# A change to a kernel

A Trainium2 kernel in Tile. Each change is traced through the code before it is run; then its result is given, and at the end why.

## The inputs

From the reference program:

~~~python
D_MODEL = 1024
BATCH = 1
SEQ = 1024
DEPTH = 1
PLE_DIM = 256
POOL_GROUPS = 4
POOL_WIDTH = D_MODEL // 2
POOL_GROUP_DIM = POOL_WIDTH // POOL_GROUPS
POOL_WINDOWS = (2, 4, 8, 16)
MAX_WINDOW = 16
LRU_WIDTH = D_MODEL
LRU_HEADS = 8
LRU_HEAD_DIM = LRU_WIDTH // LRU_HEADS
CONV_WIDTH = 4
LRU_C = 8.0
N_BRANCHES = 2
D_FF = ((8 * D_MODEL // 3 + 255) // 256) * 256
RMS_EPS = 1e-6
IN_COLS = POOL_WIDTH + 2 * LRU_WIDTH + N_BRANCHES * D_MODEL
kernel_name = "hybrid_pool_rglru_gated_block"
_drawn_inputs = setup_inputs
def setup_inputs(seed: int = 0) -> dict:
    key = jax.random.key(seed)
    ks = jax.random.split(key, 32)
    f32 = jnp.float32
    nrm = lambda k, shape, fan_in: jax.random.normal(k, shape, f32) * (fan_in ** -0.5)
    gain = lambda k, shape: 1.0 + 0.02 * jax.random.normal(k, shape, f32)
    small = lambda k, shape: 0.02 * jax.random.normal(k, shape, f32)
    u = jax.random.uniform(ks[14], (DEPTH, LRU_WIDTH), f32, 0.9, 0.999)
    s = u ** (1.0 / LRU_C)
    lru_lambda = jnp.log(s) - jnp.log1p(-s)
    return {
        "x": jax.random.normal(ks[0], (BATCH, SEQ, D_MODEL), f32),
        "p": jax.random.normal(ks[1], (DEPTH, BATCH, SEQ, PLE_DIM), f32),
        "norm1_g": gain(ks[2], (DEPTH, D_MODEL)),
        "w_in": nrm(ks[3], (DEPTH, D_MODEL, IN_COLS), D_MODEL),
        "b_gate": small(ks[4], (DEPTH, N_BRANCHES, D_MODEL)),
        "pool_w": nrm(ks[5], (DEPTH, POOL_GROUPS, POOL_GROUP_DIM, POOL_GROUP_DIM), POOL_GROUP_DIM),
        "pool_scale": 1.0 + 0.1 * jax.random.normal(ks[6], (DEPTH, POOL_WIDTH), f32),
        "pool_proj": nrm(ks[7], (DEPTH, POOL_WIDTH, D_MODEL), POOL_WIDTH),
        "conv_w": nrm(ks[8], (DEPTH, CONV_WIDTH, LRU_WIDTH), CONV_WIDTH),
        "conv_b": small(ks[9], (DEPTH, LRU_WIDTH)),
        "w_rg": nrm(ks[10], (DEPTH, LRU_HEADS, LRU_HEAD_DIM, LRU_HEAD_DIM), LRU_HEAD_DIM),
        "b_rg": small(ks[11], (DEPTH, LRU_HEADS, LRU_HEAD_DIM)),
        "w_ig": nrm(ks[12], (DEPTH, LRU_HEADS, LRU_HEAD_DIM, LRU_HEAD_DIM), LRU_HEAD_DIM),
        "b_ig": small(ks[13], (DEPTH, LRU_HEADS, LRU_HEAD_DIM)),
        "lru_lambda": lru_lambda,
        "lru_proj": nrm(ks[15], (DEPTH, LRU_WIDTH, D_MODEL), LRU_WIDTH),
        "w_out": nrm(ks[16], (DEPTH, D_MODEL, D_MODEL), D_MODEL),
        "norm2_g": gain(ks[17], (DEPTH, D_MODEL)),
        "w_ffn_in": nrm(ks[18], (DEPTH, D_MODEL, 2 * D_FF), D_MODEL),
        "w_ffn_out": nrm(ks[19], (DEPTH, D_FF, D_MODEL), D_FF),
        "ple_norm_g": gain(ks[20], (DEPTH, D_MODEL)),
        "w_ple_gate": nrm(ks[21], (DEPTH, D_MODEL, D_MODEL), D_MODEL),
        "w_ple_proj": nrm(ks[22], (DEPTH, PLE_DIM, D_MODEL), PLE_DIM),
        "final_g": gain(ks[23], (D_MODEL,)),
    }
def setup_inputs(seed=0):
    import zlib
    import numpy as np
    out = dict(_drawn_inputs(seed))
    spreads = {}
    factors = {'norm1_g': 5.045,
     'b_gate': 8.0,
     'b_rg': 8.0,
     'b_ig': 8.0,
     'norm2_g': 4.582,
     'ple_norm_g': 8.0,
     'final_g': 2.904}
    for name, (base, spread) in spreads.items():
        noise = np.random.default_rng([zlib.crc32(name.encode()), seed]).standard_normal(out[name].shape)
        drawn = base * np.exp(spread * noise) if base else spread * noise
        out[name] = __import__('jax').numpy.asarray(drawn.astype(out[name].dtype))
    for name, factor in factors.items():
        out[name] = (out[name] * factor).astype(out[name].dtype)
    return out
~~~

## The kernel

This version passes the check below. Parts that the changes do not touch are left out, as marked.

~~~python
from collections import deque
from contextlib import ExitStack
import concourse.bass as bass
import concourse.tile as tile
from concourse import mybir
from concourse._compat import with_exitstack
F32 = mybir.dt.float32
BF16 = mybir.dt.bfloat16
F32R = mybir.dt.float32r
AF = mybir.ActivationFunctionType
ALU = mybir.AluOpType
ET = mybir.EngineType
P = 128
D = 1024
T = 1024
H = 512
KD = D // P
DFF = 2816
NJ = DFF // P
PLE = 256
KP = PLE // P
NG = 4
NH = 8
EPS = 1e-6
LRU_C = 8.0
# ... lines 26 to 34 stand in the diff
PRODUCT = {1: ("A11", "B11", "A"), 2: ("A12", "B21", "B"), 3: ("S4", "B22", "C"),
           4: ("A22", "T4", "A"), 5: ("S1", "T1", "C"), 6: ("S2", "T2", "A"), 7: ("S3", "T3", "A")}
# ... lines 37 to 42 stand in the diff
    nc = tc.nc
    act, dve, pool, pe = nc.scalar, nc.vector, nc.gpsimd, nc.tensor
    cp = ctx.enter_context(tc.tile_pool(name="cp", bufs=1))
    ap_ = ctx.enter_context(tc.tile_pool(name="ap", bufs=1))
    dp = ctx.enter_context(tc.tile_pool(name="dp", bufs=1, space=bass.MemoryType.DRAM))
    pp = ctx.enter_context(tc.tile_pool(name="pp", bufs=8, space=bass.MemoryType.PSUM))
    ctx.enter_context(tc.manual_schedule(engines={ET.PE, ET.SP, ET.DVE, ET.Activation, ET.Pool}))
    def at(name, dt=F32):
        return ap_.tile([P, T], dt, name=name, tag="a", bufs=NA)
    def ps():
        return pp.tile([P, H], F32, name="ps", tag="ps")
    def spill(name):
        return dp.tile([P, T], F32, name=name, tag=name)
    LOW, HIGH = slice(0, H), slice(H, T)
# ... lines 57 to 59 left out
    for _ in range(NWARM):
# ... lines 61 to 71 left out
    def col(base, i):
        return cv[:, base + i:base + i + 1]
    def hi(op, x):
        act.copy(op[:, :x.shape[1]], x)
    def lo(op, x):
        n = x.shape[1]
        dve.tensor_tensor(op[:, H:H + n], x, op[:, :n].bitcast(F32), ALU.subtract)
    def split(x, name):
        ops = at(name, F32R), at(name, F32R)
        for op, s in zip(ops, (LOW, HIGH)):
            hi(op, x[:, s])
        for op, s in zip(ops, (LOW, HIGH)):
            lo(op, x[:, s])
        return ops
    def split_scaled(x, scale, name):
        ops = at(name, F32R), at(name, F32R)
        for op, s in zip(ops, (LOW, HIGH)):
            act.activation(op[:, :H], x[:, s], AF.Copy, scale=scale)
        for op, s in zip(ops, (LOW, HIGH)):
            dve.scalar_tensor_tensor(op[:, H:], x[:, s], scale, op[:, :H].bitcast(F32), ALU.mult,
                                     ALU.subtract)
        return ops
    class Raw:
        def __init__(self, src):
            self.src, self.tile = src, None
        def load(self):
            if self.tile is None:
                n = self.src.shape[-1]
                self.tile = at("wr")
                nc.sync.dma_start(self.tile[:, :n], self.src)
    class Direct:
        def __init__(self, raw, a, b):
            self.raw, self.a, self.b = raw, a, b
        def load(self):
            self.raw.load()
        def first(self):
            self.x = self.raw.tile[:, self.a:self.b]
            self.op = at("w", F32R)
            hi(self.op, self.x)
        def second(self):
            lo(self.op, self.x)
            del self.x
# ... lines 114 to 129 stand in the diff
                dve.tensor_sub(s2, s1, a11)
                return s2
            if "s34" not in self.s:
# ... lines 133 to 142 stand in the diff
        def load(self):
            if self.name in ("A11", "A12"):
                self.pair.r1.load()
            else:
                self.pair.r2.load()
        def first(self):
            self.x = self.pair.sum_of(self.name)
            self.op = at("w", F32R)
            hi(self.op, self.x)
        def second(self):
            lo(self.op, self.x)
            del self.x
    def mm3(bank, wop, c, xop, first, last, more=False):
        a, b = wop[:, c * P:(c + 1) * P], wop[:, H + c * P:H + (c + 1) * P]
        pe.matmul(bank, a, xop[:, :H], start=first, stop=False, skip_group_check=more)
        pe.matmul(bank, a, xop[:, H:], start=False, stop=False, skip_group_check=more)
        pe.matmul(bank, b, xop[:, :H], start=False, stop=last, skip_group_check=more)
    def mm6(banks, wop, c, xops, first, last):
        a, b = wop[:, c * P:(c + 1) * P], wop[:, H + c * P:H + (c + 1) * P]
        for w, s, f, e in ((a, LOW, first, False), (a, HIGH, False, False), (b, LOW, False, last)):
# ... lines 163 to 181 stand in the diff
    units = []
    inserted = deque()
    def drive():
        wseq, place = [], {}
        for u in units:
            for w in u.wops:
                if id(w) not in place:
                    place[id(w)] = len(wseq)
                    wseq.append(w)
        loaded = made = done = 0
        at_w = 0
        before = None
        def after():
# ... lines 195 to 238 stand in the diff
        else:
            sq = at("sq")
            act.activation(sq, x, AF.Square)
            dve.tensor_add(ss, ss, sq)
    class Rstd:
        def __init__(self, ss, t0=0, t1=T):
            self.ss, self.t0, self.t1, self.n = ss, t0, t1, (t1 - t0) // P
        def sums(self, last=None):
            n = self.n
            m = ps()
            for i in range(n):
                t = self.t0 + i * P
                pe.matmul(m[:, i:i + 1], self.ss[:, t:t + P], mean, start=True, stop=last is None)
# ... lines 252 to 263 left out
        def spread(self, r=None, keep=True):
            r = self.r if r is None else r
            rep = at("rstd") if keep else None
            for b in range(0, self.n, 4):
                bank = ps()
                n = min(4, self.n - b)
                for i in range(n):
                    pe.matmul(bank[:, i * P:(i + 1) * P],
                              r[:, b + i:b + i + 1].broadcast_to([P, P]), ident, start=True, stop=True)
                if not keep:
                    return bank
                act.copy(rep[:, self.t0 + b * P:self.t0 + (b + n) * P], bank[:, :n * P])
            return rep
    class Acts:
        def __init__(self):
            self.op = {}
            self.a, self.b, self.t12 = {}, {}, {}
        def put(self, k, name, x):
            op = at("x" + name, F32R)
            hi(op, x)
            self.op[name, k] = op
            return op, x
        def top(self, k, x):
# ... lines 287 to 322 stand in the diff
        def unit(i, q):
            wname, xname, bname = PRODUCT[q]
            w = Sum(ws[i], wname)
            def emit():
                if (i, bname) not in banks:
# ... lines 328 to 335 stand in the diff
                    outs[i] = out_of(i)
                outs[i](q, banks[i, bname])
# ... lines 338 to 347 stand in the diff
    class Plain:
        def __init__(self, then1, then2):
            self.then = then1, then2
            self.z, self.left = None, {2, 3}
        def __call__(self, q, bank):
            if self.z is None:
                self.z = at("z"), at("z")
            self.left.discard(q)
            z1, z2 = self.z
            if q == 1:
                act.copy(z1[:, LOW], bank)
            elif q == 2:
                dve.tensor_add(z1[:, LOW], z1[:, LOW], bank)
            elif q == 6:
                act.copy(z1[:, HIGH], bank)
            elif q == 3:
                dve.tensor_add(z1[:, HIGH], z1[:, HIGH], bank)
            elif q == 5:
                act.copy(z2[:, HIGH], bank)
            elif q == 7:
                dve.tensor_add(z2[:, HIGH], z2[:, HIGH], bank)
            else:
                act.copy(z2[:, LOW], bank)
                self.then[1](z2)
            if q in (2, 3) and not self.left:
# ... lines 373 to 426 stand in the diff
                xa.top(k, xk[k])
            elif name == "B21":
# ... lines 429 to 434 stand in the diff
        lam = cv[:, C_LAM:C_LAM + NH]
# ... lines 436 to 442 stand in the diff
        pool.tensor_scalar(acc, s2, 1.0 / 17, 1.0 / 15, ALU.mult, ALU.add)
        for q in (13, 11, 9, 7, 5, 3, 1):
            pool.tensor_mul(acc, acc, s2)
            pool.tensor_scalar(acc, acc, 1.0 / q, None, ALU.add)
        pool.tensor_mul(acc, acc, s_)
        pool.tensor_scalar(mx, lam, -1.0, 0.0, ALU.mult, ALU.max)
        pool.tensor_add(acc, acc, acc)
        pool.tensor_add(acc, acc, mx)
        pool.tensor_scalar(nsp, acc, -LRU_C, None, ALU.mult)
        pool.tensor_scalar(psp, acc, LRU_C, None, ALU.mult)
        yield 0.4
    gl_spill = [spill(f"gl{c}") for c in range(NH)]
    y_spill = [spill(f"y{c}") for c in range(NH)]
# ... lines 456 to 466 stand in the diff
                                     ALU.mult, ALU.add)
            yield 1.3
        w = at("wrgo", F32R)
        xo = at("xc0", F32R), at("xc1", F32R)
# ... lines 471 to 481 stand in the diff
            def emit():
                banks.extend((ps(), ps()))
                for i in (0, 1):
                    mm3(banks[i], w, i, xo[h], True, True)
            def post():
                s = (LOW, HIGH)[h]
                act.activation(r[:, s], banks[0], AF.Sigmoid, bias=col(C_BR, c))
                act.activation(ig[:, s], banks[1], AF.Sigmoid, bias=col(C_BI, c))
# ... lines 490 to 516 stand in the diff
        yield 2.3
        dve.tensor_mul(ig, ig, gl)
        yield 1.2
        nc.sync.dma_start(y_spill[c], ig)
# ... lines 521 to 526 stand in the diff
        cur = z
        for i in range(gi + 1):
            d = 1 << i
            nxt = at("ws")
            pool.tensor_copy(nxt[:, :d], cur[:, :d])
            dve.tensor_add(nxt[:, d:], cur[:, d:], cur[:, :T - d])
            cur = nxt
            yield 1.3
        dve.tensor_mul(cur[:, :w], cur[:, :w], icnt[:, :w])
        dve.tensor_sub(cur[:, :w], cur[:, :w], z[:, :w])
        dve.scalar_tensor_tensor(cur[:, w:], cur[:, w:], 1.0 / w, z[:, w:], ALU.mult, ALU.subtract)
        yield 1.6
        wo = at("wpo", F32R)
        xo = at("pl0", F32R), at("pl1", F32R)
# ... lines 541 to 547 stand in the diff
        yield 1.6
        banks = []
        mx_ = at("mx")
        def emit():
            banks.extend((ps(), ps()))
            mm6(banks, wo, 0, xo, True, True)
        def post():
            for b, s in zip(banks, (LOW, HIGH)):
                act.activation(mx_[:, s], b, AF.Copy, scale=col(C_PS, gi))
            nc.sync.dma_start(m_spill[gi], mx_)
            have.add(("mx", gi))
        inserted.append(Unit([], emit, post))
        yield 0.5
    ZP, ZL, ZG, ZS = 0, 4, 12, 20
# ... lines 562 to 567 stand in the diff
            act.activation(z, z, AF.Gelu_apprx_tanh)
            nc.sync.dma_start(gl_spill[i - ZG], z)
            have.add(("gl", i - ZG))
        def gate(z):
            act.activation(z, z, AF.Sigmoid, bias=col(C_BG, i - ZS))
            nc.sync.dma_start(g_spill[i - ZS], z)
        return gate if i >= ZS else gelu if i >= ZG else lru if i >= ZL else pool_
    zs = []
    rest = [(ZP, ZP + 1), (ZP + 2, ZP + 3)] + [(ZS + i, ZS + i + 1) for i in range(0, 16, 2)]
    for c in range(0, NH, 2):
        zs += [(ZL + c, ZL + c + 1), (ZG + c, ZG + c + 1)] + rest[:2]
# ... lines 579 to 586 stand in the diff
            banks = {}
            parts = [(a, min(a + 4, nk)) for a in range(0, nk, 4)]
            for a, b in parts:
                w = Direct(raws, a * P, b * P)
                def emit(m=m, w=w, a=a, b=b, banks=banks):
                    if a == 0:
                        banks[m] = ps(), ps()
                    xs = xs_of()
                    for k in range(a, b):
                        mm6(banks[m], w.op, k - a, xs[k], k == 0, k == nk - 1)
                def post(m=m, b=b, banks=banks):
                    if b == nk:
                        done(m, banks[m])
                def before(m=m, a=a):
                    if pre is not None:
                        pre(m, a)
                units.append(Unit([w], emit, post, before, us=1.36 * (b - a)))
    mixed, ys = {}, {}
    t0 = {}
    gate_of = {}
    def load_gate(i):
        gate_of[i] = at("g")
        nc.sync.dma_start(gate_of[i], g_spill[i])
# ... lines 610 to 637 stand in the diff
            load_gate(m + 1)
    def done_pproj(m, banks):
        g = gate_of.pop(m)
        for b, s in zip(banks, (LOW, HIGH)):
            dve.tensor_mul(g[:, s], g[:, s], b)
        t0[m] = g
    plain([w_pproj[m] for m in range(KD)], NG, lambda: mixed, done_pproj, pre_pproj)
# ... lines 645 to 653 stand in the diff
        g = gate_of.pop(8 + m)
        for b, s in zip(banks, (LOW, HIGH)):
            dve.tensor_mul(g[:, s], g[:, s], b)
        dve.tensor_add(g, g, t0.pop(m))
        ms[m] = split(g, "m")
    plain([w_lru[m] for m in range(KD)], KD, lambda: ys, done_lru, pre_lru)
    h_spill = [spill(f"h{m}") for m in range(KD)]
    va = Acts()
    xr = {}
    def load_xr(m):
        xr[m] = at("xr")
        nc.sync.dma_start(xr[m], xT[m])
# ... lines 666 to 689 left out
    plain([w_out[m] for m in range(KD)], KD, lambda: ms, done_out, pre_out)
    f_spill = [spill(f"f{j}") for j in range(NJ)]
    def pre_fin(name):
        if name == "B11":
            if "pre" in state:
                return
            state["pre"] = True
        elif name != "T1":
            va.make(name)
        if name == "B21":
            state["norm2"].sums()
            n2 = state["norm2"]
            ratio = cp.tile([P, 8], F32, name="ratio")
# ... lines 703 to 713 stand in the diff
            g, u = self.g, self.u
            if q == 1:
                act.copy(g[:, LOW], bank)
            elif q == 2:
                dve.tensor_add(g[:, LOW], g[:, LOW], bank)
            elif q == 6:
                act.copy(g[:, HIGH], bank)
            elif q == 3:
                dve.tensor_add(g[:, HIGH], g[:, HIGH], bank)
            elif q == 5:
                act.copy(u[:, HIGH], bank)
            elif q == 7:
# ... lines 726 to 778 stand in the diff
        nc.sync.dma_start(es[m], e_spill[m])
    def ple_gate(m, s, bank, ss, last=False):
        hm = hs[m][:, s]
        g = state["gp"] = at("pg")
        g = g[:, :H]
        dve.tensor_mul(g, bank, state["rstd3"][:, s])
# ... lines 785 to 788 left out
        if m == 0:
            act.activation(ss[:, s], hm, AF.Square)
# ... lines 791 to 823 left out
    plain([w_pg[m] for m in range(KD - NHOLD)], KD, lambda: v2, done_pg, pre_pg)
# ... lines 825 to 829 left out
    for p, s in enumerate((LOW, HIGH)):
        for m in range(KD - NHOLD, KD):
            bank = []
            def emit(p=p, m=m, bank=bank):
                bank.append(ps())
                for k in range(KD):
                    if p == 1 and m == KD - NHOLD and k == 5:
                        halves[0] = Rstd(state["ss4"], 0, H)
                        halves[0].sums()
                    mm3(bank[0], tails[m][k // 4].op, k % 4, v2[k][p], k == 0, k == KD - 1)
                if p == 1 and m == KD - NHOLD:
                    rep = halves[0].spread(keep=False)
                    todo.extend((rep, i, LOW) for i in range(KD))
            def post(p=p, m=m, s=s, bank=bank):
                end = p == 1 and m == KD - 1
                sq = ple_gate(m, s, bank[0], state["ss4"], end)
                if not end:
                    some()
                    return
                while todo:
                    some()
                n4 = Rstd(state["ss4"], H, T)
                n4.sums(sq)
                rep = n4.spread(keep=False)
                for i in range(KD):
                    store(rep, i, HIGH)
            def pre(p=p, m=m):
# ... lines 857 to 860 left out
def kernel(**inputs):
# ... lines 862 to 865 left out
    def cols(v):
        return v.reshape(-1, P).T
    def tiles(w):
        k, m = w.shape
        return np.ascontiguousarray(
            w.reshape(k // P, P, m // P, P).transpose(2, 1, 0, 3)).reshape(m // P, P, k)
    vec = np.concatenate([
        cols(a["norm1_g"][0]), cols(a["b_gate"][0].reshape(-1)), cols(a["pool_scale"][0]),
# ... lines 874 to 879 stand in the diff
        "vec": vec,
        "w_in": tiles(a["w_in"][0]),
        "w_rgig": np.concatenate([a["w_rg"][0], a["w_ig"][0]], axis=2),
        "w_pool": a["pool_w"][0].transpose(1, 0, 2).reshape(P, NG * P),
        "w_pproj": tiles(a["pool_proj"][0]),
# ... lines 885 to 891 stand in the diff
    arrays = {k: np.ascontiguousarray(v) for k, v in arrays.items()}
    nc = bacc.Bacc("TRN2", target_bir_lowering=False, num_devices=1)
    args = [nc.dram_tensor(k, v.shape, F32, kind="ExternalInput").ap() for k, v in arrays.items()]
    args.append(nc.dram_tensor("outT", (KD, P, T), F32, kind="ExternalOutput").ap())
# ... lines 896 to 899 left out
    return np.ascontiguousarray(got.reshape(D, T).T).reshape(1, T, D)
~~~

## The check

Each version is built for the chip and then run in the instruction-level simulator with its race detector on. The run must end, and the outputs must be finite and agree with the reference within bounds. A version can fail by a data race, a semaphore race, a deadlock, NaN or inf, wrong values, a read of memory that it has not written, or a refusal by the build. The simulator fills memory that was never written with NaN and refuses most reads of bytes that still belong to an earlier tile. Tile gives a tile its slot at its first write; tiles of one tag take their slots in the order in which the code first writes them, while other ready work may be reordered; a deadlock over slots is found when the kernel is built.

## Change 1, to the kernel above

~~~diff
--- before.py
+++ after.py
@@ -26,9 +26,10 @@
 NA = 51
 NWARM = 10
 NHOLD = 4
-CHUNKS = ((0, 8), (8, 16), (16, 22))
+CHUNKS = ((0, 4), (4, 8), (8, 11))
 AHEAD = 2
-LOADS = 5
+LOADS = 4
+RATE = 0.5
 C_G1, C_BG, C_PS, C_CW, C_CB, C_BR, C_BI, C_LAM, C_G2, C_G3, C_GF = (
     0, 8, 24, 28, 60, 68, 76, 84, 92, 100, 108)
 NCONST = 116
@@ -37,6 +38,7 @@
 class Unit:
     def __init__(self, wops, emit, post=None, pre=None, us=2.7):
         self.wops, self.emit, self.post, self.pre, self.us = wops, emit, post, pre, us
+        self.ahead, self.loads = AHEAD, LOADS
 @with_exitstack
 def hybrid_block(ctx: ExitStack, tc: tile.TileContext, xT, pT, vec, w_in, w_rgig, w_pool,
                  w_pproj, w_lru, w_out, w_fin, w_fout, w_pg, w_pp, outT):
@@ -114,16 +116,19 @@
     class PairOf:
         def __init__(self, src1, src2):
             self.r1, self.r2, self.s = Raw(src1), Raw(src2), {}
+            self.n = src1.shape[-1] // 2
         def sum_of(self, name):
-            a11, a12 = self.r1.tile[:, LOW], self.r1.tile[:, HIGH]
-            a21, a22 = self.r2.tile[:, LOW], self.r2.tile[:, HIGH]
+            n = self.n
+            low, high = slice(0, n), slice(H, H + n)
+            a11, a12 = self.r1.tile[:, :n], self.r1.tile[:, n:2 * n]
+            a21, a22 = self.r2.tile[:, :n], self.r2.tile[:, n:2 * n]
             if name[0] == "A":
                 return {"A11": a11, "A12": a12, "A21": a21, "A22": a22}[name]
             if name in ("S1", "S2"):
                 if "s12" not in self.s:
                     self.s["s12"] = at("s12")
                 t = self.s["s12"]
-                s1, s2 = t[:, LOW], t[:, HIGH]
+                s1, s2 = t[:, low], t[:, high]
                 if name == "S1":
                     dve.tensor_add(s1, a21, a22)
                     return s1
@@ -133,10 +138,10 @@
                 self.s["s34"] = at("s34")
             t = self.s["s34"]
             if name == "S3":
-                dve.tensor_sub(t[:, LOW], a11, a21)
-                return t[:, LOW]
-            dve.tensor_sub(t[:, HIGH], a12, self.s["s12"][:, HIGH])
-            return t[:, HIGH]
+                dve.tensor_sub(t[:, low], a11, a21)
+                return t[:, low]
+            dve.tensor_sub(t[:, high], a12, self.s["s12"][:, high])
+            return t[:, high]
     class Sum:
         def __init__(self, pair, name):
             self.pair, self.name = pair, name
@@ -163,19 +168,37 @@
             for bank, xop in zip(banks, xops):
                 pe.matmul(bank, w, xop[:, s], start=f, stop=e)
     background = deque()
+    have = set()
     credit = [0.0]
+    def step(g):
+        try:
+            return next(g)
+        except StopIteration:
+            background.remove(g)
+            return 0.0
     def run_background(us):
-        credit[0] = min(credit[0] + us, 4.0)
-        while background and credit[0] > 0:
-            g = background[0]
-            try:
-                cost = next(g)
-            except StopIteration:
-                background.popleft()
-                continue
-            credit[0] -= cost
-            if len(background) > 1:
-                background[0], background[1] = background[1], background[0]
+        credit[0] = min(credit[0] + us, 3.0)
+        waiting = []
+        while credit[0] > 0:
+            g = next((g for g in list(background)[:2] if g not in waiting), None)
+            if g is None:
+                return
+            cost = step(g)
+            if cost is None:
+                waiting.append(g)
+            else:
+                credit[0] -= cost
+                if g in background and len(background) > 1 and background[0] is g:
+                    background[0], background[1] = background[1], background[0]
+    def force(*keys):
+        while any(k not in have for k in keys):
+            assert background or inserted, keys
+            for g in list(background)[:2]:
+                step(g)
+            while inserted:
+                u = inserted.popleft()
+                u.emit()
+                u.post()
     def finish(g):
         for _ in g:
             pass
@@ -195,44 +218,32 @@
             if before is not None and before.post is not None:
                 before.post()
         for u in units:
-            while True:
-                extra = inserted.popleft() if inserted else None
-                if extra is None:
-                    break
+            while inserted:
                 after()
-                before = extra
-                extra.emit()
-                run_background(0.5)
+                before = inserted.popleft()
+                before.emit()
             after()
             before = u
             for w in u.wops:
                 at_w = max(at_w, place[id(w)])
-            ahead = getattr(u, "ahead", AHEAD)
-            while loaded < len(wseq) and loaded <= at_w + ahead + 1 + LOADS:
+            last = min(at_w + u.ahead, len(wseq) - 1)
+            while loaded < len(wseq) and loaded <= last + 1 + u.loads:
                 wseq[loaded].load()
                 loaded += 1
-            while done < len(wseq) and done <= at_w + ahead:
-                if made <= done:
-                    wseq[made].first()
-                    made += 1
+            while done < made and done <= last:
                 wseq[done].second()
                 done += 1
-                if made < len(wseq) and made <= at_w + ahead + 1:
-                    wseq[made].first()
-                    made += 1
+            while made < len(wseq) and made <= last + 1:
+                wseq[made].first()
+                made += 1
+            while done <= at_w:
+                wseq[done].second()
+                done += 1
             if u.pre is not None:
                 u.pre()
-            run_background(u.us * 0.42)
+            run_background(u.us * RATE)
             u.emit()
         after()
-    def need(key):
-        while key not in have:
-            g = background[0]
-            try:
-                next(g)
-            except StopIteration:
-                background.popleft()
-    have = set()
     def add_square(x, ss, first):
         if first:
             act.activation(ss, x, AF.Square)
@@ -287,36 +298,38 @@
             self.a[k] = x
         def bottom(self, k, x):
             self.b[k] = x
+        def source(self, k, name):
+            a, b = self.a.get(k), self.b.get(k)
+            if name == "B11":
+                return a[:, LOW]
+            if name == "B21":
+                return b[:, LOW]
+            if name == "B22":
+                return b[:, HIGH]
+            if name == "T1":
+                self.t12[k] = at("t12")
+                x = self.t12[k][:, LOW]
+                dve.tensor_sub(x, a[:, HIGH], a[:, LOW])
+            elif name == "T2":
+                x = self.t12[k][:, HIGH]
+                dve.tensor_sub(x, b[:, HIGH], self.t12[k][:, LOW])
+            elif name == "T3":
+                x = a[:, HIGH]
+                dve.tensor_sub(x, b[:, HIGH], x)
+            else:
+                x = b[:, LOW]
+                dve.tensor_sub(x, x, self.t12[k][:, HIGH])
+            return x
         def make(self, name):
             before = None
             for k in range(4):
-                a, b = self.a.get(k), self.b.get(k)
-                if name == "B11":
-                    x = a[:, LOW]
-                elif name == "T1":
-                    self.t12[k] = at("t12")
-                    x = self.t12[k][:, LOW]
-                    dve.tensor_sub(x, a[:, HIGH], a[:, LOW])
-                elif name == "B21":
-                    x = b[:, LOW]
-                elif name == "T2":
-                    x = self.t12[k][:, HIGH]
-                    dve.tensor_sub(x, b[:, HIGH], self.t12[k][:, LOW])
-                elif name == "B22":
-                    x = b[:, HIGH]
-                elif name == "T3":
-                    x = a[:, HIGH]
-                    dve.tensor_sub(x, b[:, HIGH], x)
-                else:
-                    x = b[:, LOW]
-                    dve.tensor_sub(x, x, self.t12[k][:, HIGH])
-                now = self.put(k, name, x)
+                now = self.put(k, name, self.source(k, name))
                 if before is not None:
                     lo(*before)
                 before = now
             lo(*before)
     ORDER = ("B11", "T1", "B21", "T2", "B22", "T3", "T4")
-    def strassen(acts, pairs, out_of, pre=None):
+    def strassen(acts, pairs, out_of, pre=None, nk=4, last=None):
         ws = [PairOf(*p) for p in pairs]
         banks = {}
         outs = {}
@@ -328,8 +341,8 @@
                     banks[i, bname] = ps()
                 bank = banks[i, bname]
                 first = q in (1, 2, 5)
-                for k in range(4):
-                    mm3(bank, w.op, k, acts.op[xname, k], first and k == 0, k == 3,
+                for k in range(nk):
+                    mm3(bank, w.op, k, acts.op[xname, k], first and k == 0, k == nk - 1,
                         not first)
             def post():
                 if i not in outs:
@@ -338,10 +351,13 @@
             u = Unit([w], emit, post)
             if pre is not None and i == 0:
                 u.pre = lambda: pre(xname)
+            elif last is not None and i == len(pairs) - 1:
+                u.pre = lambda: last(q)
             return u
         n = len(pairs)
-        seq = [(i, q) for q in (1, 5, 2, 6, 3, 7) for i in (0, 1)] + [(2, 1), (0, 4), (1, 4)]
-        for i in range(2, n - 1):
+        seq = [(i, q) for q in (1, 5, 2, 6, 3, 7) for i in range(3)] + [(3, 1)]
+        seq += [(i, 4) for i in range(3)]
+        for i in range(3, n - 1):
             seq += [(i, 5), (i, 2), (i, 6), (i, 3), (i, 7), (i + 1, 1), (i, 4)]
         seq += [(n - 1, q) for q in (5, 6, 3, 7, 2, 4)]
         units.extend(unit(i, q) for i, q in seq)
@@ -373,54 +389,49 @@
                 self.then[0](z1)
     ps_raw = [at("pr") for _ in range(KP)]
     xk = [at("x") for _ in range(KD)]
-    nc.sync.dma_start(ps_raw[0], pT[0])
-    wpp = [Raw(w_pp[m]) for m in range(KD)]
-    wpp_ops = [Direct(r, 0, PLE) for r in wpp]
-    wpp[0].load()
-    nc.sync.dma_start(ps_raw[1], pT[1])
+    wpp_ops = [Direct(Raw(w_pp[m]), 0, PLE) for m in range(KD)]
+    for k in range(KP):
+        nc.sync.dma_start(ps_raw[k], pT[k])
+        wpp_ops[k].load()
     act.dma_start(cv, vec)
-    wpp[1].load()
-    for k in range(2):
+    for k in range(KD):
         nc.sync.dma_start(xk[k], xT[k])
-    wpp[2].load()
-    wpp[3].load()
+        if KP + k < KD:
+            wpp_ops[KP + k].load()
     e_spill = [spill(f"e{m}") for m in range(KD)]
     pops = [split(r, "p") for r in ps_raw]
     ss1 = at("ss")
     norm1 = Rstd(ss1)
-    def load_x(k):
-        nc.sync.dma_start(xk[k], xT[k])
+    state = {}
     def ple_unit(m):
         banks = []
         w = wpp_ops[m]
         def emit():
             banks.extend((ps(), ps()))
-            if m == KD - 1:
+            if m == 5:
                 norm1.sums()
             for k in range(KP):
                 mm6(banks, w.op, k, pops[k], k == 0, k == KP - 1)
+            if m == 6:
+                state["rstd1"] = norm1.spread()
         def post():
             e = at("e")
             act.copy(e[:, LOW], banks[0])
             dve.tensor_copy(e[:, HIGH], banks[1])
             nc.sync.dma_start(e_spill[m], e)
         def pre():
-            if m < 3:
-                load_x(2 + 2 * m)
-                load_x(3 + 2 * m)
-            add_square(xk[m], ss1, m == 0)
+            if m < KD // 2:
+                for k in (2 * m, 2 * m + 1):
+                    add_square(xk[k], ss1, k == 0)
         u = Unit([w], emit, post, pre)
-        u.ahead = 3 if m < 3 else 9
+        u.ahead = 2 if m < 4 else 2 * m - 5
         return u
     for m in range(KD):
         units.append(ple_unit(m))
     xa = Acts()
-    state = {}
     def normed(x, g):
         dve.scalar_tensor_tensor(x, x, g, state["rstd1"], ALU.mult, ALU.mult)
     def pre_z(name):
-        if "rstd1" not in state:
-            state["rstd1"] = norm1.spread()
         for k in range(4):
             if name == "B11":
                 normed(xk[k], col(C_G1, k))
@@ -429,6 +440,8 @@
                 normed(xk[4 + k], col(C_G1, 4 + k))
                 xa.bottom(k, xk[4 + k])
         xa.make(name)
+        if name == "T4":
+            have.add("xa")
     sc = cp.tile([P, 8, NH], F32, name="sc")
     e_, d_, s_, s2, acc, mx, nsp, psp = (sc[:, i, :] for i in range(8))
     def softplus():
@@ -436,7 +449,7 @@
         act.activation(e_, lam, AF.Abs)
         act.activation(e_, e_, AF.Exp, scale=-1.0)
         pool.tensor_scalar(d_, e_, 2.0, None, ALU.add)
-        yield 0.4
+        yield None
         dve.reciprocal(d_, d_)
         pool.tensor_mul(s_, e_, d_)
         pool.tensor_mul(s2, s_, s_)
@@ -456,11 +469,13 @@
     g_spill = [spill(f"g{i}") for i in range(16)]
     m_spill = [spill(f"mx{i}") for i in range(NG)]
     def chain(c, z):
+        while "xa" not in have:
+            yield None
         wr = at("wrg")
         nc.sync.dma_start(wr[:, :2 * P], w_rgig[c])
         xc = at("xc")
         act.activation(xc, z, AF.Identity, scale=col(C_CW, 3 * NH + c), bias=col(C_CB, c))
-        yield 1.2
+        yield None
         for j in (2, 1, 0):
             d = 3 - j
             dve.scalar_tensor_tensor(xc[:, d:], z[:, :T - d], col(C_CW, j * NH + c), xc[:, d:],
@@ -471,11 +486,12 @@
         hi(w, wr[:, :2 * P])
         hi(xo[0], xc[:, LOW])
         hi(xo[1], xc[:, HIGH])
-        yield 0.8
+        yield None
         lo(w, wr[:, :2 * P])
         lo(xo[0], xc[:, LOW])
+        yield 1.1
         lo(xo[1], xc[:, HIGH])
-        yield 1.6
+        yield 0.7
         r, ig = at("r"), at("ig")
         def half(h):
             banks = []
@@ -490,27 +506,27 @@
                 have.add(("rg", c, h))
             return Unit([], emit, post)
         inserted.append(half(0))
-        yield 0.3
+        yield None
         inserted.append(half(1))
         while ("rg", c, 1) not in have:
-            yield 0.7
+            yield None
         th, q = at("th"), at("q")
         act.activation(th, r, AF.Tanh, scale=psp[:, c:c + 1])
         act.activation(r, r, AF.Exp, scale=nsp[:, c:c + 1])
-        yield 1.2
         act.activation(q, r, AF.Square)
         dve.tensor_mul(ig, ig, xc)
         yield 1.2
+        yield None
         dve.scalar_tensor_tensor(th, q, 1.0, th, ALU.add, ALU.mult)
         dve.tensor_scalar(th, th, 0.0, None, ALU.max)
         yield 1.9
         act.activation(th, th, AF.Sqrt)
         pool.memset(th[:, 0:1], 1.0)
+        while ("gl", c) not in have:
+            yield None
         gl = at("gl")
-        while ("gl", c) not in have:
-            yield 0.5
         nc.sync.dma_start(gl, gl_spill[c])
-        yield 1.2
+        yield None
         dve.tensor_mul(ig, ig, th)
         yield 1.2
         dve.tensor_tensor_scan(ig, r, ig, 0.0, ALU.mult, ALU.add)
@@ -521,6 +537,8 @@
         have.add(("y", c))
     wpo = {}
     def pooling(gi, z):
+        while "xa" not in have:
+            yield None
         w = 2 << gi
         wr = at("wrp")
         nc.sync.dma_start(wr[:, :P], w_pool[:, gi * P:(gi + 1) * P])
@@ -541,7 +559,7 @@
         hi(wo, wr[:, :P])
         hi(xo[0], cur[:, LOW])
         hi(xo[1], cur[:, HIGH])
-        yield 0.8
+        yield None
         lo(wo, wr[:, :P])
         lo(xo[0], cur[:, LOW])
         lo(xo[1], cur[:, HIGH])
@@ -562,6 +580,8 @@
     def then(i):
         def lru(z):
             background.append(chain(i - ZL, z))
+            if i == ZL + NH - 1:
+                background.append(begin_mixed())
         def pool_(z):
             background.append(pooling(i, z))
         def gelu(z):
@@ -579,8 +599,11 @@
         rest = rest[2:]
     zs += rest
     background.append(softplus())
+    def last_z(q):
+        if q == 6:
+            have.add("free")
     strassen(xa, [(w_in[a], w_in[b]) for a, b in zs],
-             lambda i: Plain(then(zs[i][0]), then(zs[i][1])), pre_z)
+             lambda i: Plain(then(zs[i][0]), then(zs[i][1])), pre_z, last=last_z)
     def plain(srcs, nk, xs_of, done, pre=None, cols=0):
         for m, src in enumerate(srcs):
             raws = Raw(src)
@@ -610,28 +633,25 @@
     def reload(src, into, key, name):
         x = at(name)
         nc.sync.dma_start(x, src)
-        yield 0.2
-        into[key] = split(x, name)
+        yield None
+        yield None
+        ops = into[key] = at(name, F32R), at(name, F32R)
+        hi(ops[0], x[:, LOW])
+        hi(ops[1], x[:, HIGH])
+        yield None
+        lo(ops[0], x[:, LOW])
+        lo(ops[1], x[:, HIGH])
+        have.add((name, "op", key))
         yield 1.4
-    def start_mixed():
-        while background:
-            run_background(1e9)
-        for u in inserted:
-            pass
+    def begin_mixed():
+        while "free" not in have or any(("mx", g) not in have for g in range(NG)):
+            yield None
+        for gi in range(NG):
+            background.append(reload(m_spill[gi], mixed, gi, "mx"))
+        load_gate(0)
     def pre_pproj(m, a):
         if m == 0:
-            while any(("y", c) not in have for c in range(NH)) or any(
-                    ("mx", g) not in have for g in range(NG)):
-                if background:
-                    credit[0] = 0
-                    run_background(3.0)
-                while inserted:
-                    e = inserted.popleft()
-                    e.emit()
-                    e.post()
-            for gi in range(NG):
-                finish(reload(m_spill[gi], mixed, gi, "mx"))
-            load_gate(0)
+            force(*[("y", c) for c in range(NH)], *[("mx", "op", g) for g in range(NG)])
             for c in range(NH):
                 background.append(reload(y_spill[c], ys, c, "y"))
         if m + 1 < KD:
@@ -645,9 +665,10 @@
     ms = {}
     def pre_lru(m, a):
         if m == 0 and a == 0:
-            while background:
-                run_background(1e9)
+            force(*[("y", "op", c) for c in range(4)])
             load_gate(8)
+        if m == 0 and a == 4:
+            force(*[("y", "op", c) for c in range(4, NH)])
         if a == 0 and m + 1 < KD:
             load_gate(8 + m + 1)
     def done_lru(m, banks):
@@ -703,11 +724,11 @@
             dve.reciprocal(ratio, norm1.r)
             dve.tensor_mul(ratio, ratio, n2.r)
             state["ratio"] = ratio
-        if name == "T2":
+        if name == "T3":
             state["rep2"] = state["norm2"].spread(state["ratio"])
     class Gated:
         def __init__(self, j):
-            self.j, self.g, self.u = j, None, None
+            self.j, self.g, self.u, self.left = j, None, None, 7
         def __call__(self, q, bank):
             if self.g is None:
                 self.g, self.u = at("fg"), at("fu")
@@ -726,53 +747,101 @@
                 dve.tensor_add(u[:, HIGH], u[:, HIGH], bank)
             else:
                 dve.tensor_mul(u[:, LOW], bank, state["rep2"][:, LOW])
-            self.seen = getattr(self, "seen", 0) + 1
-            if self.seen == 7:
-                rep = state["rep2"]
-                dve.tensor_mul(g, g, rep)
-                act.activation(g, g, AF.Silu)
-                dve.tensor_mul(u[:, HIGH], u[:, HIGH], rep[:, HIGH])
+            self.left -= 1
+            if not self.left:
                 background.append(self.last())
         def last(self):
-            yield 0.1
-            dve.tensor_mul(self.u, self.u, self.g)
+            rep, g, u = state["rep2"], self.g, self.u
+            dve.tensor_mul(g, g, rep)
+            act.activation(g, g, AF.Silu)
+            dve.tensor_mul(u[:, HIGH], u[:, HIGH], rep[:, HIGH])
+            yield 1.9
+            yield None
+            dve.tensor_mul(u, u, g)
+            f_tile[self.j] = u
             yield 1.2
-            nc.sync.dma_start(f_spill[self.j], self.u)
-            have.add(("f", self.j))
-    strassen(va, [(w_fin[j], w_fin[NJ + j]) for j in range(NJ)], Gated, pre_fin)
-    hs, fs = {}, {}
-    v2 = {}
+            if self.j % 2:
+                background.append(hidden_ops(self.j // 2))
+    f_tile = {}
+    f_spill = {(n, k): dp.tile([P, T], F32, name=f"f{n}_{k}", tag=f"f{n}_{k}")
+               for n in ORDER for k in range(NJ // 2)}
+    def hidden_ops(k):
+        while ("T4", 0) not in va.op:
+            yield None
+        acts = Acts()
+        acts.top(k, f_tile.pop(2 * k))
+        acts.bottom(k, f_tile.pop(2 * k + 1))
+        for name in ORDER:
+            x = acts.source(k, name)
+            yield 0.7
+            op, _ = acts.put(k, name, x)
+            yield None
+            lo(op, x)
+            nc.sync.dma_start(f_spill[name, k], op.bitcast(F32))
+            yield 0.7
+        have.add(("f", k))
+    hs, v2 = {}, {}
+    class Loaded:
+        def __init__(self, k0, n):
+            self.k0, self.n, self.op = k0, n, {}
+        def make(self, name):
+            for k in range(self.n):
+                self.op[name, k] = at("f" + name, F32R)
+                nc.sync.dma_start(self.op[name, k].bitcast(F32), f_spill[name, self.k0 + k])
+    class Residual:
+        def __init__(self, c, i):
+            self.c, self.i, self.left = c, i, [4, 3]
+        def __call__(self, q, bank):
+            h = hs[2 * self.i], hs[2 * self.i + 1]
+            for t, s in {1: ((0, LOW),), 2: ((0, LOW),), 6: ((0, HIGH),), 3: ((0, HIGH),),
+                         5: ((1, HIGH),), 7: ((1, HIGH),), 4: ((1, LOW),)}[q]:
+                dve.tensor_add(h[t][:, s], h[t][:, s], bank)
+                self.left[t] -= 1
+                if not self.left[t] and self.c == len(CHUNKS) - 1:
+                    done_fout(2 * self.i + t)
+    def done_fout(m):
+        if "ss3" not in state:
+            state["ss3"] = at("ss")
+            first = True
+        else:
+            first = False
+        v2[m] = split_scaled(hs[m], col(C_G3, m), "v2")
+        add_square(hs[m], state["ss3"], first)
+    def load_h(i):
+        for m in (2 * i, 2 * i + 1):
+            hs[m] = at("h")
+            nc.sync.dma_start(hs[m], h_spill[m])
+    chunks = [Loaded(k0, k1 - k0) for k0, k1 in CHUNKS]
+    def next_chunk(c):
+        def last(q):
+            if c == len(CHUNKS):
+                return
+            if q == 6:
+                force(*[("f", k) for k in range(CHUNKS[c][1])])
+            for name in {6: ("B11", "T1"), 3: ("B21",), 7: ("T2",), 2: ("B22",), 4: ("T3",)}.get(q, ()):
+                chunks[c].make(name)
+            if c == 0 and q == 2:
+                load_h(0)
+            if c == 0 and q == 4:
+                load_h(1)
+        return last
+    strassen(va, [(w_fin[j], w_fin[NJ + j]) for j in range(NJ)], Gated, pre_fin,
+             last=next_chunk(0))
+    for c, (k0, k1) in enumerate(CHUNKS):
+        def pre_fout(name, c=c):
+            if name == "B11" and c == 0:
+                load_h(2)
+            if name == "T1":
+                chunks[c].make("T4")
+            if name == "T2" and c == 0:
+                load_h(3)
+        strassen(chunks[c], [(w_fout[2 * i, :, k0 * 2 * P:k1 * 2 * P],
+                              w_fout[2 * i + 1, :, k0 * 2 * P:k1 * 2 * P]) for i in range(KD // 2)],
+                 lambda i, c=c: Residual(c, i), pre_fout, k1 - k0, next_chunk(c + 1))
     def run_all():
         while background:
-            run_background(1e9)
-    def pre_fout(c, m, a):
-        j0, j1 = CHUNKS[c]
-        if m == 0 and a == 0:
-            run_all()
-            if c == 0:
-                for j in range(j0, j1):
-                    finish(reload(f_spill[j], fs, j, "f"))
-            if c + 1 < len(CHUNKS):
-                for j in range(*CHUNKS[c + 1]):
-                    background.append(reload(f_spill[j], fs, j, "f"))
-        if c == 0 and a == 0:
-            for i in ((0, 1) if m == 0 else (m + 1,)):
-                if i < KD:
-                    hs[i] = at("h")
-                    nc.sync.dma_start(hs[i], h_spill[i])
-    def done_fout(c, m, banks):
-        for b, s in zip(banks, (LOW, HIGH)):
-            dve.tensor_add(hs[m][:, s], hs[m][:, s], b)
-        if c == len(CHUNKS) - 1:
-            if m == 0:
-                state["ss3"] = at("ss")
-            v2[m] = split_scaled(hs[m], col(C_G3, m), "v2")
-            add_square(hs[m], state["ss3"], m == 0)
-    for c, (j0, j1) in enumerate(CHUNKS):
-        plain([w_fout[m, :, j0 * P:j1 * P] for m in range(KD)], j1 - j0,
-              lambda j0=j0, j1=j1: [fs[j] for j in range(j0, j1)],
-              lambda m, banks, c=c: done_fout(c, m, banks),
-              lambda m, a, c=c: pre_fout(c, m, a))
+            for g in list(background)[:2]:
+                step(g)
     es = {}
     def load_e(m):
         es[m] = at("e")
@@ -874,6 +943,7 @@
         cols(a["conv_w"][0].reshape(-1)), cols(a["conv_b"][0]), cols(a["b_rg"][0].reshape(-1)),
         cols(a["b_ig"][0].reshape(-1)), cols(a["lru_lambda"][0]), cols(a["norm2_g"][0]),
         cols(a["ple_norm_g"][0]), cols(a["final_g"])], axis=1)
+    blocks = [2 * k + i for k0, k1 in CHUNKS for i in (0, 1) for k in range(k0, k1)]
     arrays = {
         "xT": a["x"][0].T.reshape(KD, P, T),
         "pT": a["p"][0, 0].T.reshape(KP, P, T),
@@ -885,7 +955,7 @@
         "w_lru": tiles(a["lru_proj"][0]),
         "w_out": tiles(a["w_out"][0]),
         "w_fin": tiles(a["w_ffn_in"][0]),
-        "w_fout": tiles(a["w_ffn_out"][0]),
+        "w_fout": tiles(a["w_ffn_out"][0].reshape(NJ, P, D)[blocks].reshape(DFF, D)),
         "w_pg": tiles(a["w_ple_gate"][0]),
         "w_pp": tiles(a["w_ple_proj"][0]),
     }
~~~

### Trace

1. The hunks, in order.
- Constants: `CHUNKS` now counts pairs of blocks (4, 4, 3); `LOADS` 4; `RATE`; `Unit.ahead`, `Unit.loads`.
- `PairOf`: half width `n`; sums at `[0,n)` and `[H,H+n)` of `s12`, `s34` (tag "a").
- Background: `step`, `yield None`, `force`; `have` moves up.
- `drive`: new order of `load`, `first`, `second`.
- `Acts.source`; `strassen` gains `nk`, `last` and three opening pairs (PSUM tag "ps", 8 slots).
- Opening loads; `norm1.sums` at m 5, `spread` at m 6; `have` key "xa".
- `softplus`, `chain`, `pooling`: yields; `begin_mixed`, `last_z`, `reload`, `pre_pproj`, `pre_lru`.
- `pre_fin`: `rep2` made at "T3"; `Gated.last`.
- New FFN output: `hidden_ops`, DRAM `f_spill[name, k]`, `Loaded`, `Residual`, `load_h`, `next_chunk`.
- Host: `blocks` permutes `w_fout`.

2. Does `Residual` rebuild both output blocks? `PRODUCT` shares banks: A takes 1, 6, then 7 or 4; B takes 2; C takes 5, 3. Only `q in (1, 2, 5)` starts a group, so a bank holds a running sum. With the order 1, 5, 2, 6, 3, 7, 4, `Plain` forms:
- z1 LOW = A(P1) + B(P2)
- z1 HIGH = A(P1+P6) + C(P5+P3)
- z2 HIGH = C(P5) + A(P1+P6+P7)
- z2 LOW = A(P1+P6+P7+P4)

`Residual` maps 1 and 2 to `(0, LOW)`, 6 and 3 to `(0, HIGH)`, 5 and 7 to `(1, HIGH)`, 4 to `(1, LOW)`. These are the same sums, added onto `h`. `left = [4, 3]` equals the count of adds per output block. `drive` calls `after()` before the next `emit`, so the read of A(P1) is traced before P6 adds to that bank. The mapping holds.

3. Does the weight layout fit? `blocks` for chunk 0 is 0,2,4,6,1,3,5,7; chunk 1 is 8,10,12,14,9,11,13,15; chunk 2 is 16,18,20,17,19,21. Chunk 2 takes columns `8*256:11*256` = 2048:2816, so `n` = 384 and `a11 = tile[:, :384]` holds blocks 16, 18, 20. `hidden_ops(k)` takes top `f_tile[2k]` and bottom `f_tile[2k+1]`; `Loaded` reads `k0 + k` = 8, 9, 10, giving tops 16, 18, 20. `hi` writes `op[:, :384]`, `lo` writes 512:896, and `mm3` with c up to `nk - 1` = 2 reads up to column 384 and 896. No unwritten column is read.

4. Is `rep2` made before its first use? It is now read at q 4 and in `Gated.last`. The unit (0,7) has xname "T3" and its pre runs ahead of (0,4). `left` reaches 0 first at (0,4). The in-place sources keep their order in `ORDER`: T3 overwrites `a[:, HIGH]` after T1 read it, T4 overwrites `b[:, LOW]` after B21 was split. Closed by `if name == "T3"`.

5. PSUM slots with three opening pairs. After q 1: 3 banks; after q 5: 6; q 2 takes B0, B1, B2, each freed by its own post. At (0,2) in the FFN, `norm2.sums()` takes one more: 6 + 1 + B0 = 8, B1 then reuses the sums bank once `v` is formed. An inserted unit takes 2, and the post of the unit before it is traced first, so 6 + 2 = 8. In the first `strassen`, `chain` waits for "xa", set at (0,4). At "T3" the C banks are free for the two banks of `spread`. The count reaches 8 and does not pass it.

6. The new `drive` loop. For the first unit `at_w` = 0, `last` = 2: loads 0..7, `first` 0..3, then `while done <= at_w` gives `second` 0. The next unit runs `second` for 1..3 and `first` for 4. S2's `first` is written as `dve.tensor_sub(s2, s1, a11)` and follows S1 in sequence; S4 follows S2. For a `first` that needs `r1`, the q 1 unit of that pair loaded it earlier, and S1 loads `r2`. Every operand has its `second` before its `emit`.

7. Opening. `norm1.sums()` at m 5 follows the squares traced at m 0..3 (k up to 7); `rstd1` at m 6 precedes `pre_z`. `xk` tiles are first written in code order by the DMAs. The lines where `r` is formed are left out.

8. Can `force` spin at build time? It steps only the first two generators. `hidden_ops(0)` waits for `("T4", 0)` in `va.op`, made in the pre of (0,4), before `Gated.last` of j 1 exists. `begin_mixed` waits for "free" and the four "mx" keys; "free" is set at q 6 of the last pair. While `begin_mixed` idles in the first two places, the other place keeps advancing, so a `pooling` queued behind it still finishes. For `force(("f", 0..7))` and `("f", 0..10)`, `Gated.last` of j 21 and `hidden_ops(10)` wait on nothing. The loops end.

9. Are the loaded operands made before use? For a chunk, B11 and T1 come at q 6 of the previous last pair, B21 at 3, T2 at 7, B22 at 2, T3 at 4, and T4 at the pre of (0,5). With n = 4 the sequence is the opening, (3,1), (0..2,4), then (3; 5,6,3,7,2,4), so `last` sees each q once. `hs[0..3]` load before chunk 0, `hs[4,5]` at (0,1), `hs[6,7]` at (0,6), ahead of (2,1) and (3,1). Each `f_spill[name, k]` is stored whole by `hidden_ops` before `force` returns.

10. Is the new DMA operand legal? `self.op[name, k].bitcast(F32)` is the destination, so source and destination are both float32. The Trainium skill, "DMA: Bandwidth & Descriptors", says that a float32r destination always casts and that casting needs the GpSimd queue; the view avoids that on `nc.sync`. Whether a matmul may read as float32r what a DMA wrote as float32, the Trainium skill does not say; the bits are those `hi` and `lo` wrote into an F32R tile. A small doubt stays.

11. Slots of tag "a", `NA = 51`. In chunk 0 the live tiles are: 28 operands at the peak, 8 `hs`, and weights. All 28 live together at (0,7) to (3,1), since T4 is loaded at (0,5) and pair 3 still needs every name. Weights: four pairs open give up to 8 raw tiles, up to 6 or 7 sum tiles, and 4 operand tiles (`ahead` 2, plus current, plus one). At (0,7) the upper bound is 28 + 8 + 8 + 7 + 4 = 55, yet raws die early: once S3, S4 and A22 are made. At (0,7), position 15, `first` has reached position 18, (3,1); `r1` of pairs 0..2 is dead after S3, as are `s12` and `s34` soon after; `r2` of 0..2 lives until A22. Live: 3 `r2`, 2 raws of pair 3, about 3 `s34`, 4 operands = 12, total 48. Background adds to it: any `hidden_ops` left over from the FFN, with up to 2 `f_tile`, `t12` and an operand. `rstd1` and `rep2` are dead by then only after `Gated.last` of j 21.

12. The FFN middle. `va` holds 28 operands to the end, `rep2` 1, `Gated` 2 to 4, weights about 4 operands, 4 to 5 raws, 2 sums: about 43. `f_tile` now stays in SBUF. DVE cost per pair of j: `Gated.last` 2 × 3.1, `hidden_ops` 7 × 1.4 = 9.8, total 16; credit is 14 units × 1.35 = 18.9, capped at 3. Each `yield None` ends a generator's turn, so `hidden_ops` advances about one name per unit, 7 to 8 units of 14; the queue keeps pace. `hidden_ops` holds 4 to 5 tiles, giving 47 to 50. At the last pair, chunk 0 loads as `va` names die: at q 6, B11 and T1 are dead (8 for 8); B21 is loaded at q 3 while `va`'s B21 lives to q 2, but T2 has died. Then `load_h` adds 2 and 2 as T3 and B21 die. In chunk 2, `v2` adds 2 tiles per block, but only 21 operands are held. The totals stay just under or at 51, and the margin cannot be fixed exactly.

13. Weighing. No fault certain on every schedule was found. The likeliest is a slot deadlock on tag "a" (steps 11, 12), where the counts come within one to three tiles of 51 under `manual_schedule`; next is a refusal of the bitcast DMA. The riskiest new access is the read of `f_spill[name, self.k0 + k]`, closed by `force(*[("f", k) ...])`. The forecast is a pass, with a deadlock as the near alternative.

Verdict before the run: it passes the check (chance of passing: 52 in 100).

### Result

The version passed the check. It also gave the right result on a Trainium2 chip.

## Why change 1 passed

A near version deadlocked:

~~~text
DeadlockException: Deadlock detected!
Tile xB22_5390 (needed by I-5391, InstTensorCopy from kernel.py::77) is waiting for a slot of tag 'a' of pool 'ap' (bufs=51); all of that tag's slots are held by fg_5111, fg_5132, fg_5153, fu_5112, fu_5133, fu_5154, rstd_5314, s34_5294, s34_5341, s34_5361, t12_4803, t12_4807, t12_4812, t12_4817, w_5296, w_5343, w_5363, w_5380, wr_4890, wr_4923, wr_4959, wr_4992, wr_5028, wr_5358, xB11_4791, xB11_4793, xB11_4796, xB11_4799, xB21_5211, xB21_5213, xB21_5216, xB21_5219, xB22_5382, xB22_5384, xB22_5387, xT1_4805, xT1_4809, xT1_4814, xT1_4819, xT2_5299, xT2_5302, xT2_5306, xT2_5310, xr_4526, xr_4528 [cut]
[cut]
~~~

From that version to this one:

~~~diff
--- before.py
+++ after.py
@@ -725,5 +725,5 @@
             dve.tensor_mul(ratio, ratio, n2.r)
             state["ratio"] = ratio
-        if name == "T2":
+        if name == "T3":
             state["rep2"] = state["norm2"].spread(state["ratio"])
     class Gated:
~~~

The tightest place is tag "a" (`NA = 51`) in the opening of `strassen(va, …)`, now three pairs wide. The rule comes from the message: a tile whose first write finds all 51 slots held waits, and here the holders are likely released only after the unit (0,3), whose `mm3` needs the waiting tile.

In the near version `spread` ran at `name == "T2"`. Its `at("rstd")` was therefore live from (0,6): `rstd_5314` follows `xT2_5310`. At (0,3), `va.make("B22")` asked for its fourth operand, `xB22_5390`. The printed holders are 3 `fg`, 3 `fu`, 1 `rstd`, 3 `s34`, 4 `t12`, 4 `w`, 6 `wr` and 19 operands (4 + 4 + 3 + 4 + 4), which makes 43. The list is cut after two `xr`, so the last eight are likely the eight source tiles of `va`, giving 51.

`if name == "T3"` moves the `rstd` tile to (0,7). That leaves the 51st slot to the fourth `xB22`, so by this count the margin is zero. The move is safe because `rep2` is first read at q 4 and in `Gated.last`, both after (0,7). The earlier kernel had `"T2"` too, but it opened two pairs and so held fewer `fg`, `fu`, `s34` and `wr` tiles. The deadlock is found at build, so no program reached a chip.

The trace in hindsight. Steps 11 to 13 named the right risk, slots of tag "a", but counted chunk 0 and the FFN middle. They never counted the FFN opening, where the near version needed a 52nd slot. Step 4 read `if name == "T3"` only as ordering and missed that it frees that slot.

Step 2, "then 7 or 4": bank A takes both. Step 11, `rstd1` "dead by then only after `Gated.last` of j 21": the message lists one `rstd`, the tile of `rep2`, so `rstd1` was already released. Step 11, "about 3 `s34`" at (0,7): `second` has reached (2,7) there, the last read of `s34` for pairs 0..2, so those three tiles are no longer held.

Step 7 rested on left-out lines; step 11's leftover `hidden_ops` and step 12's pacing were estimates. The pass settles the slot doubt, and the chip run settles step 10's bitcast DMA.

To carry over. When a change opens more pairs at once in a loop whose tiles share one tag, count that tag's live tiles at each first write in the opening, where source tiles, `t12` and operands are live together. Check whether a moved allocation such as `spread` lands before or after that peak.
